# A change to a kernel

A Trainium2 kernel in raw Bass for eight cores. Each change is traced through the code before it is run; then its result is given, and at the end why.

## The inputs

From the reference program:

~~~python
D_MODEL = 1024
BATCH = 8
SEQ = 2048
DEPTH = 2
A_DILATION_PAIRS = ((128, 1), (512, 4), (2048, 16))
A_GROUPS = len(A_DILATION_PAIRS)
A_HEADS = 4
A_HEAD_DIM = 128
A_QK_WIDTH = A_GROUPS * A_HEADS * A_HEAD_DIM
A_OUT_WIDTH = A_HEADS * A_HEAD_DIM
A_BLOCK = 128
ROPE_THETA = 10000.0
NEG_INF = -1e30
B_WIDTH = 512
B_KERNEL = 31
C_WIDTH = D_MODEL
C_KERNEL = 3
FFN_HIDDEN = -(-8 * D_MODEL // (3 * 256)) * 256
PLE_DIM = 256
N_EVEN = (DEPTH + 1) // 2
N_ODD = DEPTH // 2
DN_ALPHA = float((2 * DEPTH) ** 0.25)
DN_BETA = float((8 * DEPTH) ** -0.25)
LN_EPS = 1e-5
EVEN_IN_WIDTH = 3 * A_QK_WIDTH + 2 * B_WIDTH
EVEN_OUT_WIDTH = A_OUT_WIDTH + B_WIDTH
kernel_name = "hybrid_dilated_attn_conformer_shortconv_deepnorm"
def setup_inputs(seed: int = 0) -> dict:
    key = jax.random.key(seed)
    ks = jax.random.split(key, 19)
    d = D_MODEL
    def nrm(k, shape, scale):
        return jax.random.normal(k, shape, jnp.float32) * scale
    return {
        "x": nrm(ks[0], (BATCH, SEQ, d), 1.0),
        "p": nrm(ks[1], (DEPTH, BATCH, SEQ, PLE_DIM), 1.0),
        "even_w_in": nrm(ks[2], (N_EVEN, d, EVEN_IN_WIDTH), d ** -0.5),
        "even_w_out": nrm(ks[3], (N_EVEN, EVEN_OUT_WIDTH, d), EVEN_OUT_WIDTH ** -0.5 * DN_BETA),
        "conf_conv_w": nrm(ks[4], (N_EVEN, B_KERNEL, B_WIDTH), B_KERNEL ** -0.5),
        "conf_conv_b": nrm(ks[5], (N_EVEN, B_WIDTH), 0.02),
        "conf_ln_g": 1.0 + nrm(ks[6], (N_EVEN, B_WIDTH), 0.02),
        "conf_ln_b": nrm(ks[7], (N_EVEN, B_WIDTH), 0.02),
        "odd_w_in": nrm(ks[8], (N_ODD, d, 3 * C_WIDTH), d ** -0.5),
        "odd_conv_w": nrm(ks[9], (N_ODD, C_KERNEL, C_WIDTH), C_KERNEL ** -0.5),
        "odd_w_out": nrm(ks[10], (N_ODD, C_WIDTH, d), C_WIDTH ** -0.5 * DN_BETA),
        "ln_mix_g": 1.0 + nrm(ks[11], (DEPTH, d), 0.02),
        "ln_mix_b": nrm(ks[12], (DEPTH, d), 0.02),
        "ln_ffn_g": 1.0 + nrm(ks[13], (DEPTH, d), 0.02),
        "ln_ffn_b": nrm(ks[14], (DEPTH, d), 0.02),
        "ffn_w_in": nrm(ks[15], (DEPTH, d, 2 * FFN_HIDDEN), d ** -0.5),
        "ffn_w_out": nrm(ks[16], (DEPTH, FFN_HIDDEN, d), FFN_HIDDEN ** -0.5 * DN_BETA),
        "ple_w_proj": nrm(ks[17], (DEPTH, PLE_DIM, d), PLE_DIM ** -0.5),
        "ple_w_gate": nrm(ks[18], (DEPTH, d, d), d ** -0.5),
    }
~~~

## The kernel

This version passes the check below. Parts that the changes do not touch are left out, as marked.

~~~python
import numpy as np
import concourse.bass as bass
import concourse.mybir as mybir
from concourse.bass_utils import run_bass_kernel_spmd
F32 = mybir.dt.float32
BF16 = mybir.dt.bfloat16
AF = mybir.ActivationFunctionType
ALU = mybir.AluOpType
T = 2048
D = 1024
NT = 16
FF = 2816
# ... lines 13 to 17 left out
K = 1024
BASE = 16512
R_A = BASE
R_B = R_A + 64 * K
R_C = R_B + 32 * K
R_C_SZ = 50 * K
R_W1 = R_C + R_C_SZ
RING = R_W1 + 16 * K
MISC = RING + 16 * K
# ... lines 27 to 72 left out
ms28 ms29 cast1 xt0 ms30 mb13 ms31 mb14 xt1 sq6 cast2 xt2 sq7 cast3 sq8 mb15 sq9 xt3 sq10 cast4 xt4 cast5 cast6 si0
# ... lines 74 to 109 left out
def listed(text):
    out = []
    for word in text.split():
        kind = word.rstrip("0123456789.")
        numbers = tuple(int(n) for n in word[len(kind):].split("."))
        out.append((kind, numbers if len(numbers) > 1 else numbers[0]))
# ... lines 116 to 118 left out
def build():
# ... lines 120 to 122 left out
    x_d = din("x", [T, D])
# ... lines 124 to 127 left out
    ewout_d = din("even_w_out", [128, 8, D])
# ... lines 129 to 135 left out
    owout_d = din("odd_w_out", [128, 8, D])
    lmg_d = din("ln_mix_g", [2, D])
    lmb_d = din("ln_mix_b", [2, D])
    lfg_d = din("ln_ffn_g", [2, D])
    lfb_d = din("ln_ffn_b", [2, D])
    fwin_d = din("ffn_w_in", [2, NF, 128, 8, 256])
    fwout_d = din("ffn_w_out", [2, 128, NF, D])
    pwp_d = din("ple_w_proj", [2, 128, 2, D])
    pwg_d = din("ple_w_gate", [2, 128, 8, D])
    rope_d = din("rope", [4, 64, 2, 512])
    out_d = nc.dram_tensor("out", [T, D], F32, kind="ExternalOutput").ap()
    scr = [nc.dram_tensor("scr%d" % hp, [T, 3 - hp, 256], F32, kind="Internal").ap() for hp in range(2)]
    xs = nc.dram_tensor("xs", [32, 128, D], BF16, kind="Internal").ap()
    scs = [nc.dram_tensor("scs%d" % hp, [2, T, 4], F32, kind="Internal").ap() for hp in range(2)]
    def sb(name, shape, dt, off):
        return nc.alloc_sbuf_tensor_at(name, list(shape), dt, offset=off)
    def sb2(name, shape, dt, off, step):
        return [sb("%s%d" % (name, i), shape, dt, off + i * step) for i in range(2)]
    x_tok = sb("x_tok", [128, NT, D], F32, R_A)
# ... lines 155 to 161 left out
    xf = [sb("xf0", [128, 8, 512], F32, R_A + 40 * K), sb("xf1", [128, 8, 512], F32, R_C + 16640)]
    wf = [sb("wf0", [128, 8, 256], F32, R_A + 56 * K), sb("wf1", [128, 8, 256], F32, R_C + 16640 + 16 * K)]
    Wglu = sb("Wglu", [128, 8, 1024], BF16, R_C)
    Zt = sb("Zt", [128, 64, 130], BF16, R_C)
    WmixE = sb("WmixE", [128, 8, D], BF16, R_C)
    Z = sb("Z", [128, 64, 16, 8], BF16, R_C + 16640)
    Zn = sb("Zn", [128, 16, 512], BF16, R_C)
    attnT = sb("attnT", [128, 4, T], BF16, R_C + 16640)
    th = sb("th", [128, 1024], F32, R_C + 16640 + 8 * K)
    yh = sb("yh", [128, 1024], F32, R_C + 16640 + 12 * K)
    L0 = sb2("La", [128, 3, 256], F32, R_C + 16640 + 8 * K, 3 * K)
    L0a = sb("La2", [128, 2, 256], F32, R_C + 16640 + 14 * K)
    Wt = sb2("Wt", [128, 8, 3, 128], BF16, R_C + 16640 + 16 * K, 6 * K)
    base = sb("base", [128, 384], BF16, R_C + 16640 + 28 * K)
    convT = sb("convT", [128, 4, T], BF16, R_C + 16640 + 16 * K)
    off_tail = R_C + 16640 + 32 * K
# ... lines 178 to 184 left out
    hTf = sb("hTf", [128, 4, T], BF16, R_C)
    hTq = sb("hTq", [128, 6, 512], BF16, R_C)
    ringx = sb2("ringx", [128, 8, 256], BF16, R_C + 8 * K, 4 * K)
    Wpg = sb("Wpg", [128, 8, D], BF16, R_C + 16 * K)
    Wpp = sb("Wpp", [128, 2, D], BF16, R_C + 32 * K)
    lnp2 = sb("lnp2", [128, 2, D], F32, R_C + 36 * K)
    sigt1 = sb("sigt1", [128, D], F32, R_C + 44 * K)
    yT = sb("yT", [128, 8, T], BF16, R_C)
    ub = sb2("ub", [128, 2 + T], F32, R_C + 32 * K, 8224)
    ube = [sb("ube0", [128, 2 + T], F32, R_W1 + 4 * K), sb("ube1", [128, 2 + T], F32, R_C + 8 * K - 32)]
    Wmix = sb("Wmix", [128, 8, D], BF16, R_W1)
    Wfo = sb2("Wfo", [128, 4, D], BF16, R_W1, 8 * K)
    ring = [sb("ring%d" % i, [128, 8, 256], BF16, RING + i * 4 * K) for i in range(4)]
    wqkv = ring + sb2("wx", [128, 8, 256], BF16, R_A + 32 * K, 4 * K)
    cursor = [MISC]
    def misc(name, shape, dt):
        n = int(np.prod(shape[1:])) * (4 if dt == F32 else 2)
        t_ = sb(name, shape, dt, cursor[0])
        cursor[0] += (n + 31) // 32 * 32
        return t_
    ident = misc("ident", [128, 128], BF16)
    identf = misc("identf", [128, 128], F32)
    dlt = misc("dlt", [128, 8], BF16)
    maskf = misc("maskf", [128, 256], F32)
    clg = misc("clg", [128, 4], F32)
    clb = misc("clb", [128, 4], F32)
    ocw = misc("ocw", [128, 8, 3], F32)
    off_dg0 = cursor[0]
    sgt = [misc("sgt%d" % i, [128, 512], F32) for i in range(2)]
    ctmp = [misc("ctmp%d" % i, [128, 512], F32) for i in range(2)]
    off_dg1 = cursor[0]
# ... lines 216 to 221 stand in the diff
    ccbB = sb("ccbB", [128, 512], F32, off_dg1)
    ext = sb2("ext", [128, 8, 256], BF16, off_dg1, 4 * K)
    L0b = sb("La3", [128, 256], F32, off_dg1)
# ... lines 225 to 231 stand in the diff
    L1 = [sb("Lb%d" % i, [128, 4, 2, 256], F32, R_A + o * K) for i, o in enumerate((8, 16, 40, 48))]
    cst = sb("cst", [128, 16, 6], F32, cursor[0] + 4 * K + 512)
# ... lines 234 to 239 stand in the diff
    mhalf, warm = mhalf2[:, 0:1], mhalf2[:, 1:2]
    ST = misc("ST", [128, 6, 16, 4], F32)
    assert cursor[0] <= 229376, cursor[0]
    PD = [nc.alloc_psum_tensor("pd%d" % i, [128, 1024], F32) for i in range(3)]
    PTB = [nc.alloc_psum_tensor("ptb%d" % i, [128, 1024], BF16) for i in range(2)]
    def half(i):
        return PD[i // 2][:, (i % 2) * 512:(i % 2) * 512 + 512]
    sem = nc.alloc_semaphore
    pool_const, dve_const, d_prm = sem("pool_const"), sem("dve_const"), sem("d_prm")
    d_ring = [sem("d_ring%d" % i) for i in range(4)]
    d_x = [sem("d_x%d" % i) for i in range(8)]
    d_xf = [[sem("d_xf%d%d" % (b, i)) for i in range(4)] for b in range(2)]
    d_wf, act_cx, dve_cw = [sem("d_wf%d" % i) for i in range(6)], sem("act_cx"), sem("dve_cw")
    d_rope = [(sem("d_rope0"), 32), (sem("d_rope1"), 16), (d_wf[0], 32), (d_wf[1], 32)]
    act_rc = sem("act_rc")
# ... lines 255 to 270 left out
    d_wmix, d_lnp1, d_lnp1b, d_lnp2 = sem("d_wmix"), sem("d_lnp1"), sem("d_lnp1b"), sem("d_lnp2")
# ... lines 272 to 274 left out
    act_cast1, pe_tr1, act_xT1 = sem("act_cast1"), sem("pe_tr1"), sem("act_xT1")
    d_wfo = [sem("d_wfo%d" % i) for i in range(2)]
    d_rx = [sem("d_rx%d" % i) for i in range(2)]
    d_ple = sem("d_ple")
    pe_fi, act_silu, dve_h = sem("pe_fi"), sem("act_silu"), sem("dve_h")
    pe_fo, dve_acc, dve_bn2, dve_mv2 = sem("pe_fo"), sem("dve_acc"), sem("dve_bn2"), sem("dve_mv2")
    pool_rs2, dve_xg2, dve_aff2, dve_x3 = sem("pool_rs2"), sem("dve_xg2"), sem("dve_aff2"), sem("dve_x3")
    act_cast2, dve_x2T = sem("act_cast2"), sem("dve_x2T")
    d_xs, d_xb = ([sem("d_%s%d" % (n, i)) for i in range(2)] for n in ("xs", "xb"))
    d_p = [sem("d_p%d" % i) for i in range(2)]
    pe_gate, act_sig, pe_proj, dve_sig = sem("pe_gate"), sem("act_sig"), sem("pe_proj"), sem("dve_sig")
    act_cast3, pe_tr3, act_xT3 = sem("act_cast3"), sem("pe_tr3"), sem("act_xT3")
    d_out = [sem("d_out%d" % i) for i in range(4)]
    dve_ub0, pe_ob, pe_oc, pe_oh = sem("dve_ub0"), sem("pe_ob"), sem("pe_oc"), sem("pe_oh")
    d_ext = [sem("d_ext%d" % i) for i in range(2)]
# ... lines 290 to 295 stand in the diff
    PE_ORDER, ACT_ORDER, DVE_ORDER, POOL_ORDER, SP_ORDER = orders()
    LEAD = [(u % 4, u // 4) for u in range(16)]
    AMID = {8: 0, 10: 1, 12: 2, 14: 3}
    def end_units(s):
        n = s - NT + 4
        return [n] if NT <= s < NT + 4 else []
    def layer_order(l):
        if l == 0:
            out = [{"oc": ("mo", v, 0)}.get(k) or ("in",) + LEAD[v] for k, v in PE_ORDER if k in ("oc", "in")]
        else:
            out = []
            for s in range(NT + 8):
                if s < NT:
                    out.append(("mo", s, 0))
                    if s in AMID:
                        out.append(("in",) + LEAD[AMID[s]])
                out += [("in",) + LEAD[n] for n in end_units(s)]
                if s >= 3 and s - 3 < NT:
                    out.append(("tr1", s - 3, 0))
            out += [("in",) + LEAD[n] for n in range(8, 16)]
        for pi in range(4):
            if pi:
                out += [("in", f, tc) for f in range(*FG[pi]) for tc in range(4)]
            out += [("out", pi, t) for t in range(NT)]
        for c in range(5):
            q = c - 1
            if c < 4:
                for f in range(*FG[4]):
                    out.append(("in", f, c))
                    if q >= 0 and f >= 18:
                        out.append(("tr2", 4 * q + f - 18, 0))
                    if l == 0 and c >= 2 and f in (16, 20, 21):
                        out.append(("tr3", 4 * (q - 1) + {16: 1, 20: 2, 21: 3}[f], 0))
# ... lines 329 to 336 stand in the diff
                t = 4 * q + i
                if l == 1 and t == NT - 1:
# ... lines 339 to 353 stand in the diff
    TURNS = [[u for u in o if u[0][:2] != "tr"] for o in ORDER]
    SCORED = sum(k == "oc" or k == "in" for k, v in PE_ORDER[:PE_ORDER.index(("s", 47))])
    def pairs_of(turns, late, first):
        pairs, held = {}, [(first + i) % 3 for i in range(3)]
        for i, u in enumerate(turns):
            p = next(p for p in held if p != 2 or i >= late)
            held.remove(p)
            held.append(p)
            pairs[u] = p
        return pairs
    PAIR = [pairs_of(TURNS[0], SCORED, 0)]
    PAIR.append(pairs_of(TURNS[1], 0, (PAIR[0]["odb", 0, 3] + 72) % 3))
    FORMER = [{u: next((w for w in t[:i][::-1] if PAIR[l][w] == PAIR[l][u]), None) for i, u in enumerate(t)} for l, t in
              enumerate(TURNS)]
    ODD0 = PAIR[0]["odb", 0, 3]
# ... lines 369 to 371 left out
    def freed(l, u):
# ... lines 373 to 376 left out
            return dve_h, 88 * l + IN_NO[a, b] + 1
        if kind == "out":
            return dve_acc, 80 * l + 16 * a + b + 1
        if kind == "gate":
            return act_sig, 16 * l + a + 1
        if kind == "proj":
            return dve_sig, 16 * l + a + 1
        return (dve_u if kind == "od" else dve_y), OD_NO[a, b] + 1
    def odd_half(n, w):
        return half((2 * ODD0 + 3 * (n - 8) + w) % 6)
    def hidden_tile(l, f, tc):
        i = LEAD.index((f, tc)) if f < 4 else 16
        if i < 4:
            return pT[i // 2][:, i % 2, :]
        if l == 0 and i < 8:
# ... lines 392 to 397 stand in the diff
        if 20 <= k < 28:
            return pe_ob, 32 if k == 27 else 24 if k >= 24 else 16 if k == 23 else 8
        l = int(k >= 28)
        return pe_fi, 88 * l + max(IN_NO[k - FK[l], tc] for tc in range(4)) + 1
    def h_done(l, pi, tc):
        return 88 * l + max(IN_NO[f, tc] for f in range(*FG[pi])) + 1
    BANK0 = [u for u in PE_ORDER if u[0] in ("z", "cb", "mb", "t")]
    BEFORE = dict(zip(BANK0[1:], BANK0))
    def rows_of(m):
        hp, t = divmod(m, 16)
        if hp:
            return [Uk[t // 2][:, t % 2, :], L1[t // 4][:, t % 4, 0, :], L1[t // 4][:, t % 4, 1, :]], d_l1[t // 4], 16
        if t % 3 == 2:
            return [L0a[:, 0, :], L0a[:, 1, :], L0b[:]], d_l0[2], 32 * (t // 3 + 1)
        return [L0[t % 3][:, g, :] for g in range(3)], d_l0[t % 3], 16 * (t // 3 + 1)
# ... lines 413 to 431 left out
    def tensor_program(pe):
# ... lines 433 to 687 left out
        def odd_back(t):
# ... lines 689 to 693 left out
            transpose_tile(castd[t % 2], 1, 8).then_inc(pe_tr3, 1)
# ... lines 695 to 742 left out
        def layer_tail(l):
# ... lines 744 to 746 left out
            for kind, a, b in ORDER[l][32 * (1 - l):]:
# ... lines 748 to 751 left out
                elif kind == "tr2":
                    continue
                elif kind == "tr3":
                    odd_back(a)
                elif kind == "mo":
                    t = a
                    if t % 4 == 0:
                        pe.wait_ge(dve_y, 29 + t // 4)
                    if t < 3:
                        pe.wait_ge(dve_u, (31, 32, 32)[t])
                        pe.wait_ge(dve_y, (29, 31, 32)[t])
# ... lines 763 to 770 left out
                elif kind == "out":
# ... lines 772 to 780 left out
                    elif t % 4 == 0:
                        pe.wait_ge(dve_h, h_done(l, pi, t // 4))
                    turns = [(hf, ff) for hf in range(2) for ff in range(nf)]
                    if fresh:
                        turns = [(hf, ff) for hf in range(2) for ff in range(5)] + [(0, 5), (1, 5)]
                    for hf, ff in turns:
                        if fresh and (hf, ff) == (0, 5):
                            pe.wait_ge(dve_h, h_done(l, pi, t // 4))
                        ht = hidden_tile(l, FG[pi][0] + ff, t // 4)[:, t % 4 * 128:(t % 4 + 1) * 128]
                        wo = Wfo[pi % 2][:, ff, :] if pi < 4 else Wfo[ff // 4][:, ff % 4, :]
                        mm = pe.matmul(bank[:, hf * 512:(hf + 1) * 512], lhsT=ht, rhs=wo[:, hf * 512:(hf + 1) * 512],
                                       start=(ff == 0), stop=(ff == nf - 1))
                    mm.then_inc(pe_fo, 1)
                elif kind == "gate":
                    t = a
# ... lines 796 to 802 stand in the diff
                                           rhs=Wpg[:, c, hf * 512:(hf + 1) * 512], start=(c == 0), stop=(c == 7))
                        if l == 1 and t == NT - 1:
                            mm.then_inc(pe_gate, 1)
                    if l == 0 or t < NT - 1:
                        mm.then_inc(pe_gate, 1)
                elif kind == "proj":
                    t = a
                    q = t // 4
                    pe.wait_ge(d_p[q % 2], 16 * (2 * l + q // 2 + 1))
                    for hf in range(2):
                        for c in range(2):
                            mm = pe.matmul(bank[:, hf * 512:(hf + 1) * 512],
                                           lhsT=pT[q % 2][:, c, (t % 4) * 128:(t % 4 + 1) * 128],
                                           rhs=Wpp[:, c, hf * 512:(hf + 1) * 512], start=(c == 0), stop=(c == 1))
                    mm.then_inc(pe_proj, 1)
                elif kind == "od":
# ... lines 819 to 823 left out
                elif kind == "odb":
                    j, tc = a, b
                    odd_third(2, OD_NO[j, tc], j, tc, bank[:, 0:512]).then_inc(pe_ob, 1)
        def short_conv_rest():
            for n in range(8, 32):
                j, tc = divmod(n, 4)
                if n == 8:
                    pe.wait_ge(dve_y, 7)
# ... lines 832 to 834 left out
                if n == 9:
                    pe.wait_ge(dve_y, 8)
# ... lines 837 to 839 left out
                else:
                    pe.wait_ge(dve_y, max(n - 1, 8))
                odd_third(2, n, j, tc, odd_half(n, 2)).then_inc(pe_ob, 1)
# ... lines 843 to 852 left out
    def scalar_program(act):
# ... lines 854 to 954 left out
        def even_mixer():
# ... lines 956 to 963 left out
            for kind, v in ACT_ORDER:
# ... lines 965 to 998 left out
                elif kind == "xt":
# ... lines 1000 to 1008 left out
        def squares(l, t):
# ... lines 1010 to 1013 left out
            act.activation(out=xT[:, :, t * 128:(t + 1) * 128], in_=x_tok[:, t, :].rearrange("p (c n) -> p c n", c=8),
                           func=AF.Square, bias=mv[:, t, 3:4], accum_out=mv[:, t, 1:2]).then_inc(act_ln1, 1)
        def cast1(l, t):
# ... lines 1017 to 1020 left out
            elif l:
                act.wait_ge(dve_x2T, 15 + t)
# ... lines 1023 to 1027 left out
        def xT3_move(t):
            act.wait_ge(pe_tr3, t + 1)
            act.activation(out=xT[:, :, t * 128:(t + 1) * 128], in_=PTB[1][:].rearrange("p (c n) -> p c n", c=8),
                           func=AF.Copy).then_inc(act_xT3, 1)
# ... lines 1032 to 1042 left out
        def cast2(l, t):
            n, dst = 16 * l + t, gate_tile(l, t)
            act.wait_ge(dve_aff2, n + 1)
            if l == 0 and t >= 12:
                act.wait_ge(dve_x2T, t - 1)
            elif t >= 4:
                act.wait_ge(dve_x2T, n - 3)
            elif t < 2:
                act.wait_ge(pe_tr1, 16 * l + 15 + t)
            else:
                act.wait_ge(dve_aff1, 16 * l + 16)
            act.activation(out=dst[:], in_=x_tok[:, t, :], func=AF.Copy).then_inc(act_cast2, 1)
            act.wait_ge(act_cast2, n + 1)
            if n >= 2:
                act.wait_ge(d_xs[t % 2], 16 * (n // 2))
            act.dma_start(out=xs[n], in_=dst[:]).then_inc(d_xs[t % 2], 16)
        def cast3(t):
            act.wait_ge(dve_x3, t + 1)
            if t >= 2:
                act.wait_ge(pe_tr3, t - 1)
# ... lines 1063 to 1068 left out
        def sigmoid(l, t):
            act.wait_ge(pe_gate, 16 * l + t + 1)
            if t >= 2:
                act.wait_ge(dve_x3, 16 * l + t - 1)
            if l == 1 and t == NT - 1:
                for hf in range(2):
                    act.wait_ge(pe_gate, 32 + hf)
# ... lines 1076 to 1080 left out
        def odd_early(j2, tc):
            odd_copy(OD_NO[j2, tc], PD[PAIR[0]["od", j2, tc]][:, 0:512])
        def embedding(l):
            for c in range(5):
                q = c - 1
                if c < 4:
                    for f in range(*FG[4]):
                        if l == 0 and q >= 1:
                            if f in (18, 19):
                                cast3(4 * (q - 1) + f - 16)
                            if f in (16, 17):
                                xT3_move(4 * (q - 1) + f - 16)
                        silu(l, f, c)
                        if q >= 0 and 17 <= f < 21:
                            cast2(l, 4 * q + f - 17)
                        if l == 0 and q >= 1 and f >= 20:
# ... lines 1097 to 1130 stand in the diff
        even_mixer()
        for l in range(2):
            if l == 1:
                for s in range(NT + 8):
                    norm_slot(s)
                for n in range(8, 16):
                    silu(1, *LEAD[n])
            for kind, a, b in MAIN:
                if kind == "in":
                    silu(l, a, b)
            embedding(l)
            if l == 0:
                for n in range(8, 32):
                    odd_copy(n, odd_half(n, 0))
    def vector_program(dve):
        def rope(n, i, part):
# ... lines 1147 to 1156 left out
            dve.tensor_tensor(out=rt1[:, part, :], in0=bank, in1=rcs[:, 0, cs], op=ALU.mult)
            if part == 0:
                dve.tensor_tensor(out=rt2[:, 1, :], in0=bank, in1=rcs[:, 1, cs], op=ALU.mult).then_inc(dve_rope, 1)
            else:
                dve.scalar_tensor_tensor(out=rt2[:, 0, :], in0=bank, scalar=-1.0, in1=rcs[:, 1, cs], op0=ALU.mult,
                                         op1=ALU.mult).then_inc(dve_rope, 1)
        def masked(a):
# ... lines 1164 to 1173 left out
            for hs, n, bs, m in parts:
                d = dve.scalar_tensor_tensor(out=sS[a % 2][:, hs, 0:m], in0=sc[:, hs, 0:m], scalar=-SCALE,
                                             in1=maskf[:, 256 - m:256].unsqueeze(1).broadcast_to([128, n, m]),
                                             op0=ALU.mult, op1=ALU.add)
# ... lines 1178 to 1184 left out
        def merge_weights(batch):
# ... lines 1186 to 1198 left out
            dve.tensor_tensor(out=MW[:, sl, 1:3, :], in0=mmin[:, sl].unsqueeze(2).broadcast_to(two), in1=STL[:, sl, :, 2:4],
                              op=ALU.subtract).then_inc(dve_md, 1)
        def merge_sums(batch):
# ... lines 1202 to 1208 left out
            dve.tensor_tensor(out=mden[:, sl, 0, :], in0=MW[:, sl, 0, :], in1=src[0][:, :, 0:2], op=ALU.mult)
            dve.tensor_tensor(out=mden[:, sl, 1:3, :], in0=MW[:, sl, 1:3, :], in1=STL[:, sl, :, 0:2], op=ALU.mult).then_inc(dve_mk, 1)
# ... lines 1211 to 1216 left out
            dve.tensor_tensor(out=MW[:, sl], in0=MW[:, sl], in1=msum[:, sl].unsqueeze(2).broadcast_to([128, t1 - t0, 3, 2]),
                              op=ALU.mult).then_inc(dve_mw, 1)
        def merge(m):
# ... lines 1220 to 1224 left out
            for h in range(2):
                acc = L[0][:, h * 128:(h + 1) * 128]
                d = dve.scalar_tensor_tensor(out=acc, in0=L[1][:, h * 128:(h + 1) * 128], scalar=MW[:, t, 1, h:h + 1], in1=acc,
                                             op0=ALU.mult, op1=ALU.add)
# ... lines 1229 to 1232 left out
            for h in range(2):
                d = dve.scalar_tensor_tensor(out=ao[m % 4][:, h * 128:(h + 1) * 128], in0=L[2][:, h * 128:(h + 1) * 128],
                                             scalar=MW[:, t, 2, h:h + 1], in1=L[0][:, h * 128:(h + 1) * 128],
                                             op0=ALU.mult, op1=ALU.add)
            d.then_inc(dve_mg, 1)
        def gated(b):
            dve.wait_ge(act_glu, b + 1)
            dve.scalar_tensor_tensor(out=Z[:, :, b, :], in0=sgg[b % 2][:].rearrange("p (g c) -> p g c", c=8), scalar=1.0,
                                     in1=PD[b % 2][:, 0:512].rearrange("p (g c) -> p g c", c=8), op0=ALU.add,
                                     op1=ALU.mult).then_inc(dve_glu, 1)
# ... lines 1243 to 1246 left out
        def conv_move(c):
            dve.wait_ge(pe_conv, c + 1)
            sl = slice(64 * c, 64 * c + 64)
            dve.tensor_tensor(out=Z[:, 8 * c:8 * c + 8],
                              in0=PD[2][:].rearrange("p (g a c) -> p g a c", g=8, a=16),
                              in1=ccbB[:, sl].rearrange("p (g c) -> p g c", g=8).unsqueeze(2).broadcast_to([128, 8, 16, 8]),
                              op=ALU.add).then_inc(dve_yc, 1)
        def conv_statistics(i):
# ... lines 1255 to 1259 left out
            for a in range(4 * i, 4 * i + 4):
                dve.bn_aggr(out=mv[:, a, 0:2], in_=cst[:, a, :]).then_inc(dve_cmv, 1)
        def conv_norm(i):
            if i == 0:
                dve.wait_ge(pool_crs, 2)
            for a in range(4 * i, 4 * i + 4):
                dve.tensor_scalar(out=Zn[:, a, :].rearrange("p (g c) -> p g c", c=8), in0=Z[:, :, a, :], scalar1=mv[:, a, 2:3],
                                  scalar2=mv[:, a, 3:4], op0=ALU.mult, op1=ALU.add).then_inc(dve_cz, 1)
        def conv_product(b):
            ah, j = BACK[b]
            dve.wait_ge(act_cs, b + 1)
            dve.scalar_tensor_tensor(out=convT[:, j, :].rearrange("p (u a) -> p u a", a=16)[:, :, 8 * ah:8 * ah + 8],
                                     in0=th[:].rearrange("p (u a) -> p u a", a=8), scalar=1.0,
                                     in1=yh[:].rearrange("p (u a) -> p u a", a=8), op0=ALU.add, op1=ALU.mult).then_inc(dve_cp, 1)
# ... lines 1274 to 1336 left out
                    affine1(0, v)
                elif kind == "hi":
                    hidden(0, *LEAD[v])
        def statistics(t, ready, n):
            dve.wait_ge(ready, n)
            st = stt[t % 2]
            dve.bn_stats(out=st[:, 0, :], in_=x_tok[:, t, 0:512])
            return dve.bn_stats(out=st[:, 1, :], in_=x_tok[:, t, 512:1024])
        def affine1(l, t):
            n, xt = 16 * l + t, x_tok[:, t, :]
            if t == 0:
                dve.wait_ge(d_lnp1, 16 * (l + 1))
                dve.wait_ge(d_lnp1b, 16 * (l + 1))
            dve.wait_ge(act_ln1, n + 1)
            dve.scalar_tensor_tensor(out=xt, in0=xt, scalar=mv[:, t, 3:4], in1=lnp1g[l][:], op0=ALU.add,
# ... lines 1352 to 1358 stand in the diff
            dve.wait_ge(dve_mv2, 16 * l + t + 1)
            dve.scalar_tensor_tensor(out=xt, in0=xt, scalar=mv[:, t, 0:1], in1=lnp2[:, 0, :], op0=ALU.subtract,
                                     op1=ALU.mult).then_inc(dve_xg2, 1)
        def shift2(l, t):
            xt = x_tok[:, t, :]
            dve.wait_ge(pool_rs2, 16 * l + t + 1)
            dve.wait_ge(dve_xg2, 16 * l + t + 1)
            dve.scalar_tensor_tensor(out=xt, in0=xt, scalar=mv[:, t, 2:3], in1=lnp2[:, 1, :], op0=ALU.mult,
                                     op1=ALU.add).then_inc(dve_aff2, 1)
        def hidden(l, f, tc):
            n = 88 * l + IN_NO[f, tc]
            pi = next(i for i, (f0, f1) in enumerate(FG) if f0 <= f < f1)
            dve.wait_ge(act_silu, n + 1)
            ht = hidden_tile(l, f, tc)
            if pi == 4 and f == 16:
                dve.wait_ge(pe_fo, 80 * l + 64 + 4 * tc)
            elif pi > 0 and f == FG[pi][0]:
                dve.wait_ge(pe_fo, 80 * l + 16 * (pi - 1) + 4 * tc + 4)
# ... lines 1377 to 1380 left out
            dve.tensor_tensor(out=ht, in0=PD[PAIR[l]["in", f, tc]][:, 512:1024], in1=sgt[n % 2][:],
                              op=ALU.mult).then_inc(dve_h, 1)
        def accumulate(l, pi, t):
            n = 80 * l + 16 * pi + t
            xt = x_tok[:, t, :]
            bank = PD[PAIR[l]["out", pi, t]]
            dve.wait_ge(pe_fo, n + 1)
            if pi == 0:
                dve.wait_ge(dve_aff1, 16 * l + t + 1)
                dve.wait_ge(act_cast1, 16 * l + t + 1)
                dve.scalar_tensor_tensor(out=xt, in0=xt, scalar=ALPHA, in1=bank[:], op0=ALU.mult,
                                         op1=ALU.add).then_inc(dve_acc, 1)
            else:
                dve.wait_ge(dve_acc, n - 15)
                dve.tensor_tensor(out=xt, in0=xt, in1=bank[:], op=ALU.add).then_inc(dve_acc, 1)
        def residual(l, t):
            n = 16 * l + t
            xt = x_tok[:, t, :]
# ... lines 1399 to 1401 left out
            dve.scalar_tensor_tensor(out=xt, in0=xt, scalar=ALPHA, in1=PD[PAIR[l]["mo", t, 0]][:], op0=ALU.mult, op1=ALU.add,
                                     accum_out=mv[:, t, 0:1]).then_inc(dve_res, 1)
            dve.wait_ge(dve_res, n + 1)
            dve.tensor_scalar_mul(out=mv[:, t, 3:4], in0=mv[:, t, 0:1], scalar1=-1.0 / D).then_inc(dve_mv1, 1)
# ... lines 1406 to 1414 left out
        def sig_mult(l, t):
            n = 16 * l + t
            dve.wait_ge(pe_proj, n + 1)
            parts = [slice(0, 512), slice(512, D)] if n == 31 else [slice(0, D)]
            for k, sl in enumerate(parts):
                dve.wait_ge(act_sig, n + 1 + k)
                dve.tensor_tensor(out=sigt[t % 2][:, sl], in0=PD[PAIR[l]["proj", t, 0]][:, sl], in1=sigt[t % 2][:, sl],
                                  op=ALU.mult).then_inc(dve_sig, 1)
                dve.wait_ge(dve_sig, n + 1 + k)
                dve.tensor_tensor(out=x_tok[:, t, sl], in0=x_tok[:, t, sl], in1=sigt[t % 2][:, sl],
                                  op=ALU.add).then_inc(dve_x3, 1)
        def odd_unit(n, j, tc, bank_h, bank_b):
# ... lines 1427 to 1429 left out
            dve.wait_ge(act_oc, n + 1)
            dve.tensor_tensor(out=u[:, 2 + a:514 + a], in0=bank_h, in1=sgt[n % 2][:], op=ALU.mult).then_inc(dve_u, 1)
            dve.wait_ge(dve_u, n + 1)
            dve.tensor_scalar_mul(out=ct[:], in0=u[:, 2 + a:514 + a], scalar1=ocw[:, j, 2:3]).then_inc(dve_ct, 1)
            dve.wait_ge(dve_ct, 3 * n + 1)
            dve.scalar_tensor_tensor(out=ct[:], in0=u[:, 1 + a:513 + a], scalar=ocw[:, j, 1:2], in1=ct[:],
                                     op0=ALU.mult, op1=ALU.add).then_inc(dve_ct, 1)
            dve.wait_ge(dve_ct, 3 * n + 2)
            dve.scalar_tensor_tensor(out=ct[:], in0=u[:, a:512 + a], scalar=ocw[:, j, 0:1], in1=ct[:],
                                     op0=ALU.mult, op1=ALU.add).then_inc(dve_ct, 1)
            dve.wait_ge(dve_ct, 3 * n + 3)
            dve.wait_ge(pe_ob, n + 1)
            dve.tensor_tensor(out=yT[:, j, tc * 512:(tc + 1) * 512], in0=bank_b, in1=ct[:], op=ALU.mult).then_inc(dve_y, 1)
        def odd_early(j2, tc):
            odd_unit(OD_NO[j2, tc], j2, tc, PD[PAIR[0]["od", j2, tc]][:, 512:1024], PD[PAIR[0]["odb", j2, tc]][:, 0:512])
# ... lines 1445 to 1455 stand in the diff
            dve.wait_ge(d_lnp2, 32 * (l + 1))
            for c in range(5):
                q = c - 1
                if c < 4:
                    for f in range(*FG[4]):
                        hidden(l, f, c)
                        if q >= 0 and f < 20:
                            shift2(l, 4 * q + f - 16)
                        if q >= 0 and f >= 20:
                            turn(l, 4 * q + f - 20)
                    for i in range(4):
                        a = 4 * c + i
                        accumulate(l, 4, a)
# ... lines 1469 to 1474 stand in the diff
                    for i in range(2):
                        dve.memset(ube[i][:, 0:2], 0.0).then_inc(dve_ub0, 1)
                    dve.wait_ge(dve_ub0, 2)
                    odd_early(0, 0)
                    turn(0, 12)
                    odd_early(1, 0)
                    turn(0, 13)
# ... lines 1482 to 1489 stand in the diff
                    if 0 < c < 4:
                        if i < 2:
                            gain2(l, 4 * c + i + 2)
                    if c == 3:
                        shift2(l, 4 * c + i)
            if l == 0:
                odd_early(0, 2)
                odd_early(1, 2)
                odd_early(0, 3)
                odd_early(1, 3)
        even_mixer()
        for l in range(2):
            if l == 1:
                for s in range(NT + 8):
                    norm_slot(s)
# ... lines 1505 to 1507 left out
                if kind == "in":
                    hidden(l, a, b)
                else:
                    accumulate(l, a, b)
            embedding(l)
            if l == 0:
                dve.wait_ge(dve_x3, 16)
                for i in range(2):
                    dve.memset(ub[i][:, 0:2], 0.0).then_inc(dve_ub0, 1)
                dve.wait_ge(dve_ub0, 4)
                for n in range(8, 32):
                    odd_unit(n, n // 4, n % 4, odd_half(n, 1), odd_half(n, 2))
    def gpsimd_program(pool):
        def load_piece(k):
            if k >= 4:
# ... lines 1523 to 1528 stand in the diff
        def load_unit(n, w):
            if n == 1:
                for i in range(2, 4):
                    pool.wait_ge(d_xf[1][i], 48)
            else:
                pool.wait_ge(pe_q, 16 * (n - 1))
                pool.wait_ge(pe_v, 8 * (n - 1))
            pool.dma_start(out=wqkv[3 * (n % 2) + w][:], in_=ewin_d[n, w]).then_inc((d_wq, d_wk, d_wv)[w][n % 2], 16)
        def load_wt(c):
            if c == 0:
                pool.wait_ge(dve_cw, 7)
                pool.wait_ge(act_cw, 1)
            if c >= 2:
                pool.wait_ge(pe_conv, c - 1)
# ... lines 1543 to 1547 left out
        def expand(c, h):
# ... lines 1549 to 1552 left out
            pool.tensor_tensor(out=Wt[1][:, 4 * h:4 * h + 4].rearrange("p g s (a c) -> p (g s a) c", c=8),
                               in0=base[:, 192 * h:192 * h + 192].unsqueeze(2).broadcast_to([128, 192, 8]),
                               in1=dlt[:].unsqueeze(1).broadcast_to([128, 192, 8]), op=ALU.mult).then_inc(pool_wt, 1)
# ... lines 1556 to 1562 left out
        def scales(tiles, ready, value, eps, done, n):
            r, m, k = mv[:, tiles, 2], mv[:, tiles, 3], tiles.stop - tiles.start
            pool.wait_ge(ready, value)
            pool.tensor_scalar(out=r, in0=mv[:, tiles, 1], scalar1=eps, scalar2=None, op0=ALU.add)
            pool.tensor_scalar(out=m, in0=mv[:, tiles, 0], scalar1=-1.0, scalar2=None, op0=ALU.mult).then_inc(pool_ve, 1)
            pool.wait_ge(pool_ve, len(scaled) + 1)
            scaled.append(n)
            pool.tensor_tensor(out=r, in0=r, in1=mhalf[:].broadcast_to([128, k]), op=ALU.pow).then_inc(done, 1)
            pool.wait_ge(done, 2 * n + 1)
            pool.tensor_tensor(out=m, in0=m, in1=r, op=ALU.mult).then_inc(done, 1)
# ... lines 1573 to 1585 left out
        def load_wmix():
            pool.wait_ge(pe_proj, 16)
            pool.wait_ge(dve_y, 8)
            pool.dma_start(out=Wmix[:], in_=owout_d).then_inc(d_wmix, 16)
        def load_wfo(l, pi):
# ... lines 1591 to 1593 left out
            else:
                pool.wait_ge(pe_fo, 80 * l + 16 * (pi - 1))
# ... lines 1596 to 1598 left out
        def load_last(l):
            pool.wait_ge(pe_fo, 80 * l + 64)
# ... lines 1601 to 1607 left out
        def load_ext(o):
            e = (o - 4) % 3
            if o < 6:
                pool.wait_ge(pe_gate, 16)
            else:
                pool.wait_ge(pe_ob, 16)
            pool.dma_start(out=ext[e][:], in_=owin_d[o]).then_inc(d_ext[e], 16)
        def scale1(l, t):
            r = mv[:, t, 2:3]
            pool.wait_ge(act_ln1, 16 * l + t + 1)
            pool.tensor_scalar(out=r, in0=mv[:, t, 1:2], scalar1=1.0 / D, scalar2=EPS, op0=ALU.mult,
                               op1=ALU.add).then_inc(pool_ve, 1)
            pool.wait_ge(pool_ve, len(scaled) + 1)
            scaled.append(t)
            pool.tensor_tensor(out=r, in0=r, in1=mhalf[:], op=ALU.pow).then_inc(pool_rs1, 1)
        def scale2(l, t):
            r = mv[:, t, 2:3]
            pool.wait_ge(dve_mv2, 16 * l + t + 1)
            pool.tensor_scalar(out=r, in0=mv[:, t, 1:2], scalar1=EPS, scalar2=None, op0=ALU.add).then_inc(pool_ve, 1)
            pool.wait_ge(pool_ve, len(scaled) + 1)
            scaled.append(t)
# ... lines 1629 to 1691 left out
    def sync_program(sp):
# ... lines 1693 to 1717 left out
        sp.dma_start(out=ccbB[:], in_=ccb_d.broadcast_to([128, 512])).then_inc(d_prm, 16)
# ... lines 1719 to 1785 left out
        def store(t):
            sp.wait_ge(dve_x3, 16 + t + 1)
            if t >= 4:
                sp.wait_ge(d_out[t % 4], 16 * (t // 4))
            sp.dma_start(out=out_d[t * 128:(t + 1) * 128, :], in_=x_tok[:, t, :]).then_inc(d_out[t % 4], 16)
        for kind, v in SP_ORDER:
            if kind == "su":
                store_u(v)
            elif kind == "ls":
                load_statistics(v)
            elif kind == "ll":
                load_rows(v)
            elif kind == "lx":
                load_x(v)
            elif kind == "lp":
                if v == 0:
                    for i in range(2):
                        sp.wait_ge(d_u[i], 32 * len(range(i, 40, 3)))
# ... lines 1804 to 1815 stand in the diff
                    sp.dma_start(out=lnp2[:, 0, :], in_=lfg_d[l:l + 1, :].broadcast_to([128, D])).then_inc(d_lnp2, 16)
                    sp.dma_start(out=lnp2[:, 1, :], in_=lfb_d[l:l + 1, :].broadcast_to([128, D])).then_inc(d_lnp2, 16)
                elif kind == "tr2":
                    back(l, a)
                elif kind == "proj" and l == 1 and a >= 2:
                    store(a - 2)
        store(14)
        for hf in range(2):
            sl = slice(hf * 512, (hf + 1) * 512)
            sp.wait_ge(dve_x3, 32 + hf)
            sp.dma_start(out=out_d[1920:2048, sl], in_=x_tok[:, 15, sl]).then_inc(d_out[3], 16)
        for i in range(4):
            sp.wait_ge(d_out[i], 80 if i == 3 else 64)
    with nc.Block() as block:
        block.tensor(tensor_program)
# ... lines 1831 to 1852 left out
def _even_columns(w):
    qk = w[:, :3072].reshape(D, 2, 6, 2, 2, 64).transpose(0, 1, 2, 4, 3, 5).reshape(D, 3072)
# ... lines 1855 to 1865 left out
def make_in_maps(inputs):
# ... lines 1867 to 1870 left out
    fw = f(inputs["ffn_w_in"]).reshape(2, D, 2, NF, 128).transpose(0, 1, 3, 2, 4).reshape(2, D, 2 * FF)
# ... lines 1872 to 1897 left out
    for b in range(8):
# ... lines 1899 to 1902 left out
        maps.append(m)
# ... lines 1904 to 1912 left out
~~~

## The check

Each version is built for the chip and then run in the instruction-level simulator with its race detector on. The run must end, and the outputs must be finite and agree with the reference within bounds. A version can fail by a data race, a semaphore race, a deadlock, NaN or inf, wrong values, a read of memory that it has not written, or a refusal by the build. The simulator fills memory that was never written with NaN and refuses most reads of bytes that still belong to an earlier tile. The race detector takes semaphore waits and drains, with what follows from them, as order. Queue order serves between TensorE's matmuls and transposes, except in the row-tile case below; on another engine it does not order a compute instruction's write after an earlier compute instruction's read, whatever the distance. It also counts as data races, when nothing orders them, two engines on one PSUM bank and 32-partition quadrant, reads included; two matmuls from different row tiles of one tiling mode into one bank and quadrant; and two Pool instructions in which different Q7 cores both read or both write the same 16 partitions, the cores being counted from each operand's start partition. A wait on an engine's compute instruction covers its earlier compute instructions. Most reads of SBUF or PSUM bytes last written under another tensor's name are refused, padding included.

## Change 1, to the kernel above

~~~diff
--- before.py
+++ after.py
@@ -216,6 +216,7 @@
     castt = [misc("castt%d" % i, [128, D], BF16) for i in range(2)]
     castg = castt + [sb("castg%d" % i, [128, D], BF16, off_dg0 + (4 + 2 * i) * K) for i in range(2)]
     x2T = [misc("x2T%d" % i, [128, 8, 128], BF16) for i in range(2)]
+    x2Tc = sb("x2Tc", [128, 8, 128], BF16, R_C + 6 * K)
     dlt32 = sb("dlt32", [128, 8], F32, off_dg0)
     Pb = sb2("Pb", [128, 1024], BF16, off_dg0, 2 * K)
     sS = [sb("sS0", [128, 4, 256], F32, off_dg0 + 4 * K), sb("sS1", [128, 4, 256], F32, off_dg1 + 4 * K)]
@@ -225,7 +226,7 @@
     pT = [misc("pT%d" % i, [128, 2, 512], BF16) for i in range(2)]
     PTt = sb2("PTt", [128, 1024], BF16, cursor[0] - 4 * K, 2 * K)
     lnp1g = [sb("lnp1g0", [128, D], F32, cursor[0]), sb("lnp1g1", [128, D], F32, off_dg1 + 4 * K)]
-    lnp1b = sb("lnp1b", [128, D], F32, off_dg0 + 4 * K)
+    lnp1b = [sb("lnp1b0", [128, D], F32, off_dg0 + 4 * K), sb("lnp1b1", [128, D], F32, cursor[0])]
     Ust = sb2("Ust", [128, 2, 256], F32, cursor[0], 2 * K) + [sb("Ust2", [128, 2, 256], F32, off_dg1 + 2 * K)]
     ao = [ao0] + [sb("ao%d" % i, [128, 256], BF16, cursor[0] + 4 * K + (0, 992, 1504)[i - 1]) for i in (1, 2, 3)]
     wfk = [sb("wfk%d" % i, [128, 4, 256], F32, o + 4 * K) for i, o in enumerate((off_dg0, off_dg1))]
@@ -234,6 +235,7 @@
     mden = sb("mden", [128, NT, 3, 2], F32, cursor[0] + 4 * K + 512)
     sigt = [misc("sigt0", [128, D], F32), sigt1]
     castd = [sb("castd0", [128, D], BF16, R_C + 48 * K), misc("castd1", [128, D], BF16)]
+    x2Td = [sb("x2Td0", [128, 8, 128], BF16, R_C + 48 * K), sb("x2Td1", [128, 8, 128], BF16, cursor[0] - 2 * K)]
     stt = [misc("stt%d" % i, [128, 2, 6], F32) for i in range(2)]
     mv = misc("mv", [128, NT, 4], F32)
     mhalf2 = misc("mhalf", [128, 2], F32)
@@ -290,6 +292,7 @@
     act_oc, dve_u, dve_ct, dve_y = sem("act_oc"), sem("dve_u"), sem("dve_ct"), sem("dve_y")
     pieces = [fwin_d[0][f] for f in range(NF - 2)]
     ODD_RING = {0: 20, 1: 21, 2: 22, 3: 23, 6: 24, 7: 25, 8: 26, 9: 27}
+    ODD_AT = len(pieces)
     pieces += [owin_d[o] for o in ODD_RING] + [fwin_d[1][f] for f in range(NF - 2)]
     FK = (0, 28)
     landed = [16 * (k // 4 + 1) for k in range(len(pieces))]
@@ -329,8 +332,8 @@
                 for i in range(4):
                     out.append(("out", 4, 4 * c + i))
             elif l == 0:
-                out += [("tr3", 9, 0), ("od", 0, 0), ("odb", 0, 0), ("tr3", 10, 0), ("tr2", 12, 0), ("od", 1, 0), ("odb", 1, 0),
-                        ("tr3", 11, 0), ("tr2", 13, 0)]
+                out += [("od", 0, 0), ("odb", 0, 0), ("tr3", 9, 0), ("tr2", 12, 0), ("od", 1, 0), ("odb", 1, 0),
+                        ("tr3", 10, 0), ("tr2", 13, 0)]
             if q < 0:
                 continue
             for i in range(4):
@@ -339,15 +342,19 @@
                     out += [("proj", t, 0), ("gate", t, 0)]
                     continue
                 out.append(("gate", t, 0))
-                if c == 4 and i < 2 or l == 1 and c == 3 and i >= 2:
+                if l == 0 and c == 4 and i < 2:
                     out.append(("tr2", t + 2, 0))
+                if l == 1 and c == 3:
+                    out.append(("tr2", t + 4, 0))
                 out.append(("proj", t, 0))
                 if l == 0 and i == 3:
                     out.append(("tr3", 4 * q, 0))
                 if l == 0 and c == 4 and i < 2:
                     out += [("od", i, 1), ("odb", i, 1)]
+                    if i == 0:
+                        out.append(("tr3", 11, 0))
         if l == 0:
-            out += [("od", 0, 2), ("odb", 0, 2), ("tr3", 13, 0), ("od", 1, 2), ("odb", 1, 2), ("tr3", 14, 0), ("tr3", 15, 0),
+            out += [("od", 0, 2), ("tr3", 13, 0), ("odb", 0, 2), ("tr3", 14, 0), ("od", 1, 2), ("tr3", 15, 0), ("odb", 1, 2),
                     ("od", 0, 3), ("odb", 0, 3), ("od", 1, 3), ("odb", 1, 3)]
         return out
     ORDER = [layer_order(0), layer_order(1)]
@@ -392,6 +399,10 @@
             return x2T[i // 2 - 2][:, 4 * (i % 2):4 * (i % 2) + 4, :].rearrange("p c n -> p (c n)")
         pi = next(i for i, (f0, f1) in enumerate(FG) if f0 <= f < f1)
         return hTf[:, f - FG[pi][0], tc * 512:(tc + 1) * 512] if pi < 4 else hTq[:, f - 16, :]
+    def turned_tile(l, t):
+        if l:
+            return (x2T + x2Td)[t % 4]
+        return (x2T + [x2Tc])[t % 3] if t < 12 else x2T[t % 2]
     def gate_tile(l, t):
         return castg[t % 2 if l == 0 and t >= 12 else t % 4]
     def piece_used(k):
@@ -796,7 +807,7 @@
                     if t == 0:
                         pe.wait_ge(d_ple, 32 * (l + 1))
                     pe.wait_ge(dve_x2T, o + t + 1)
-                    pairs = x2T[t % 2][:].rearrange("p c n -> p (c n)").rearrange("p (c n w) -> p c n w", c=4, w=2)
+                    pairs = turned_tile(l, t)[:].rearrange("p c n -> p (c n)").rearrange("p (c n w) -> p c n w", c=4, w=2)
                     for hf in range(2):
                         for c in range(8):
                             mm = pe.matmul(bank[:, hf * 512:(hf + 1) * 512], lhsT=pairs[:, c // 2, :, c % 2],
@@ -1097,34 +1108,36 @@
                             xT3_move(4 * (q - 1) + f - 18)
                 elif l == 0:
                     xT3_move(8)
-                    xT3_move(9)
+                    cast2(l, 12)
                     cast3(10)
                     odd_early(0, 0)
+                    cast2(l, 13)
+                    xT3_move(9)
                     cast3(11)
-                    cast2(l, 12)
+                    odd_early(1, 0)
                     xT3_move(10)
-                    odd_early(1, 0)
-                    cast2(l, 13)
-                    xT3_move(11)
                 for i in range(4):
                     t = 4 * q + i
                     if q >= 0:
-                        ahead = c == 4 and i < 2 or l == 1 and c == 3 and i >= 2
-                        if ahead:
+                        if l == 0 and c == 4 and i < 2:
                             cast2(l, t + 2)
                         sigmoid(l, t)
+                        if l == 1 and c == 3:
+                            cast2(l, t + 4)
                         if l == 0 and i >= 2:
                             cast3(t - 2)
                         if l == 0 and c == 4 and i < 2:
                             odd_early(i, 1)
+                            if i == 0:
+                                xT3_move(11)
             if l == 0:
                 xT3_move(12)
                 cast3(14)
                 odd_early(0, 2)
                 xT3_move(13)
                 cast3(15)
+                xT3_move(14)
                 odd_early(1, 2)
-                xT3_move(14)
                 xT3_move(15)
                 odd_early(0, 3)
                 odd_early(1, 3)
@@ -1352,7 +1365,7 @@
                                      op1=ALU.mult).then_inc(dve_xg1, 1)
             dve.wait_ge(pool_rs1, n + 1)
             dve.wait_ge(dve_xg1, n + 1)
-            dve.scalar_tensor_tensor(out=xt, in0=xt, scalar=mv[:, t, 2:3], in1=lnp1b[:], op0=ALU.mult,
+            dve.scalar_tensor_tensor(out=xt, in0=xt, scalar=mv[:, t, 2:3], in1=lnp1b[l][:], op0=ALU.mult,
                                      op1=ALU.add).then_inc(dve_aff1, 1)
         def gain2(l, t):
             xt = x_tok[:, t, :]
@@ -1445,11 +1458,15 @@
         def turn(l, t):
             n = 16 * l + t
             dve.wait_ge(d_xb[t % 2], 64 * (n // 2 + 1))
-            if n >= 2:
-                dve.wait_ge(pe_gate, n - 1)
-            else:
-                dve.wait_ge(pe_fo, 16)
-            dve.transpose(out=x2T[t % 2][:].bitcast(F32).rearrange("p c n -> p (c n)").rearrange("p (c a i) -> p a c i", c=4, a=4),
+            if l:
+                dve.wait_ge(pe_gate, max(n - 3, 16))
+                if t < 4:
+                    dve.wait_ge(pe_tr3, 16)
+            elif t < 3:
+                dve.wait_ge(pe_fo, 64)
+            else:
+                dve.wait_ge(pe_gate, t - 2 if t < 14 else t - 1)
+            dve.transpose(out=turned_tile(l, t)[:].bitcast(F32).rearrange("p c n -> p (c n)").rearrange("p (c a i) -> p a c i", c=4, a=4),
                           in_=gate_tile(l, t)[:].bitcast(F32).rearrange("p (a c j) -> p a c j", a=4, c=4)).then_inc(dve_x2T, 1)
         def embedding(l):
             o = 16 * l
@@ -1469,6 +1486,10 @@
                         statistics(a, dve_acc, 80 * l + 64 + a + 1).then_inc(dve_bn2, 1)
                         dve.wait_ge(dve_bn2, o + a + 1)
                         dve.bn_aggr(out=mv[:, a, 0:2], in_=stt[a % 2][:]).then_inc(dve_mv2, 1)
+                    if q >= 0:
+                        turn(l, 4 * q + 2)
+                        if l == 1:
+                            turn(l, 4 * q + 3)
                     for i in range(4 if c == 0 else 2):
                         gain2(l, 4 * c + i)
                 elif l == 0:
@@ -1482,8 +1503,10 @@
                 for i in range(4):
                     t = 4 * q + i
                     if q >= 0:
+                        if l == 0 and c < 4 and i == 0:
+                            turn(l, t + 3)
                         sig_mult(l, t)
-                        if i < 2 or l == 1 and c == 3:
+                        if c == 4 and i < 2 or l == 1 and c == 3 and i >= 2:
                             turn(l, t + 2)
                         if l == 0 and c == 4 and i < 2:
                             odd_early(i, 1)
@@ -1523,6 +1546,8 @@
                 s, v = piece_used(k - 4)
                 pool.wait_ge(s, v)
                 pool.wait_ge(d_ring[k % 4], landed[k - 4])
+                if k == ODD_AT:
+                    pool.wait_ge(dve_x2T, 10)
             else:
                 pool.wait_ge(pe_q, 96)
             pool.dma_start(out=ring[k % 4][:], in_=pieces[k]).then_inc(d_ring[k % 4], 16)
@@ -1804,12 +1829,12 @@
                     sp.dma_start(out=lnp1g[0][:], in_=lmg_d[0:1, :].broadcast_to([128, D])).then_inc(d_lnp1, 16)
                 else:
                     sp.wait_ge(act_exp, 188)
-                    sp.dma_start(out=lnp1b[:], in_=lmb_d[0:1, :].broadcast_to([128, D])).then_inc(d_lnp1b, 16)
+                    sp.dma_start(out=lnp1b[0][:], in_=lmb_d[0:1, :].broadcast_to([128, D])).then_inc(d_lnp1b, 16)
         for l in range(2):
             if l == 1:
-                sp.wait_ge(dve_y, 32)
+                sp.wait_ge(dve_x3, 16)
                 sp.dma_start(out=lnp1g[1][:], in_=lmg_d[1:2, :].broadcast_to([128, D])).then_inc(d_lnp1, 16)
-                sp.dma_start(out=lnp1b[:], in_=lmb_d[1:2, :].broadcast_to([128, D])).then_inc(d_lnp1b, 16)
+                sp.dma_start(out=lnp1b[1][:], in_=lmb_d[1:2, :].broadcast_to([128, D])).then_inc(d_lnp1b, 16)
             for kind, a, b in ORDER[l][32 * (1 - l):]:
                 if (kind, a, b) == ("out", 0, 0):
                     sp.wait_ge(pe_mo, 16 * (l + 1))
~~~

### Trace

Step 1. Hunks in order.
- New tensor `x2Tc` at R_C+6K, 2048 bytes.
- `lnp1b` becomes a list: entry 0 stays at off_dg0+4K, entry 1 sits at `cursor[0]` after `pT`.
- `x2Td[0]` at R_C+48K; `x2Td[1]` at cursor-2K, after `castd1`.
- `ODD_AT` = 20.
- `layer_order`: tr2, tr3, od and odb turns are moved.
- `turned_tile`: a rotation of 3 in layer 0 (t<12), of 2 for t≥12, of 4 in layer 1. The gate reads it.
- Scalar `embedding`: `cast2`, `xT3_move` and `odd_early` are reordered.
- `affine1` reads `lnp1b[l]`.
- `turn`: new waits and a new destination; new call places in vector `embedding`.
- Pool `load_piece`: an extra wait `dve_x2T, 10` at k=20.
- SP: `lnp1b[0]` and `lnp1b[1]` loads; the layer-1 wait goes from `dve_y, 32` to `dve_x3, 16`.

Step 2. Addresses. MISC = 16512 + 178*1024 = 198784. ident 256, identf 512, dlt 32, maskf 1024, clg 32, clb 32 and ocw 96 give off_dg0 = 200768. Two `sgt` and two `ctmp`, 2048 each, give off_dg1 = 208960. `castt` takes 208960..213056, `x2T` 213056..217152, `pT` 217152..221248. So `lnp1g0`, `lnp1b1` and `sigt0` all lie at 221248..225344, and `castd1` at 225344..227392, where `x2Td1` also lies. No new misc allocation was added, so the cursor and its assert are unchanged.

Step 3. Is `x2Tc` (R_C+6K..8K) free? `hTq` is 6*512*2 = 6144 bytes and ends at 6K; `ringx` starts at 8K. `hTf` covers 16K and is last read by pass pi=3. The first `x2Tc` write is turn(0,2), which waits `pe_fo, 64`, all 64 outputs of passes 0 to 3. That closes the start. At the other end, `ube1` starts at R_C+8K-32, and its memset writes bytes of `x2Tc`. That memset comes after `sig_mult(0, 11)`, which waits `pe_proj` 12. proj 11 follows gate 11 on PE, so the last `x2Tc` reader (11%3=2) has finished. `yT` row 1, tc 2 and 3 (6K..8K) comes later still.

Step 4. Layer-0 tile rotation. t=3 reuses t=0's tile and waits gate ≥1; t=5 reuses t=2's and waits 3; t=11 reuses t=8's and waits 9. t=12 uses x2T[0], held last by t=9 (9%3=0), and waits 10: exactly enough. t=13 uses x2T[1], held by t=10, and waits 11. t=14 takes the else-branch value 13, which covers t=12; t=15 waits 14, which covers t=13. All of these hold.

Step 5. Layer-1 rotation of 4. n=16..19 wait max(n-3,16)=16, plus `pe_tr3, 16` for `castd`'s bytes, which `transpose_tile(castd...)` read. t=4 has n=20 and waits 17, i.e. gate of t=0 done. t=15 has n=31 and waits 28, the gate of t=11. This fits the rotation of 4. `lnp1g1` shares x2T's bytes in layer 1, and its readers are this same DVE's `affine1` calls, from norm slots before `embedding(1)`; cast2's wait on `dve_aff2` and the later `d_xb` wait stand between them and the turns.

Step 6. Pool at k=20 waits for ten turns. Can this lock? Turns 0..11 run before column c=4; od(0,0), the first user of piece 20, stands in c=4. Turn 9's inputs need layer-0 pieces only, k<20, all earlier in the Pool order. No cycle appears in the printed lines.

Step 7. PE and ACT orders at c=4: PE has od 0 0, odb, tr3 9, tr2 12, od 1 0, odb, tr3 10. ACT has xT3_move(8), cast2(12), cast3(10), odd_early(0,0), cast2(13), xT3_move(9), cast3(11), odd_early(1,0), xT3_move(10). cast3(11) needs `pe_tr3` ≥10, i.e. tr3 9, which PE issues before od(1,0). tr3 10 stands after odb(1,0), and xT3_move(10) follows odd_early(1,0). tr3 11 follows odb(0,1), and xT3_move(11) follows odd_early(0,1). These agree. The handshakes inside `odd_back` are left out.

Step 8. The weakened SP wait. The printed lines are `sp.wait_ge(dve_x3, 16)`, then `sp.dma_start(out=lnp1g[1][:], ...)` and the load of `lnp1b[1]`. For `lnp1b[1]` (221248, sigt0's bytes): `sigt[0]` was last used in layer 0 by `sig_mult(0, 14)`, whose read is before the `dve_x3` increment 15, so count 16 covers it. The scalar engine's write of that tile precedes it through `act_sig`. `lnp1g0` was read by layer 0's affines, far earlier. This half closes by `dve_x3, 16`.

Step 9. For `lnp1g[1]`: it lies at off_dg1+4K = 213056..217152. Who else owns these bytes after layer 0's residual additions? `x2T` does, and gate 15 is done by then, since sig_mult 15 waits on proj 15 and `act_sig`. The other owner is `ext = sb2("ext", [128, 8, 256], BF16, off_dg1, 4 * K)`. One `ext` is 8*256*2 = 4096 bytes, so `ext[1]` is at off_dg1+4K, 213056..217152: the same 4096 bytes exactly.

Step 10. When is `ext[1]` alive? `ODD_RING` holds o = 0..3 and 6..9, leaving o = 4, 5, 10, 11 for `load_ext`. e=(o-4)%3 gives 0, 1, 0, 1. So o=5 and o=11 are loaded into `ext[1]`. For o=5 the Pool waits `pe_gate, 16`; for o=11 it waits `pe_ob, 16`. The release counts in `piece_used` (8 for o=0..2, 16 for o=3, 24 for o=6..8, 32 for o=9) show three pieces per pair of j, so o=5 serves units 8..15 and o=11 units 24..31. All of these run in `short_conv_rest`, up to `pe_ob` 32. The body of `odd_third` is left out, but the two DMA writes are printed.

Step 11. Is the SP write ordered with them? The old wait `dve_y, 32` came after every unit's final product, each of which waits `pe_ob, n + 1`, so all reads and loads of `ext` were behind it. The new wait, `dve_x3` 16, is met by sig_mult(0,15). On DVE that precedes odd_early(0,2), (1,2), (0,3), (1,3) and units 8..31. At that time o=5 has only been released by `pe_gate` 16: its DMA may be in flight or landed, and nothing links its completion `d_ext[1]` to SP. For o=11 the load waits on `pe_ob` 16, and nothing in it waits on `d_lnp1`. In `ORDER[0]` the printed SP branches have no od or odb wait, and `back`, though left out, serves only tr2, whose last entry is t=15, ahead of unit 8. So nothing can order the lnp1g1 DMA after units 8..31.

Step 12. Consequence. `ext[1]` (o=5) and `lnp1g1` are written by two DMAs on different queues with no order between them. The Trainium skill's DMA page says only the completion semaphore orders DMAs. The tensor reads of `ext[1]` are also unordered with the SP write. If both happened to land in a lucky order, the o=11 load would still overwrite the gain row before layer 1's `affine1` reads it.

Step 13. Weighing. Tile rotations, turn orders and `lnp1b[1]` hold in the printed lines. The early `lnp1g[1]` load does not: it meets live `ext[1]` on every schedule. Wrong values or a read under another name could follow, but the unordered pair of writes is met first. The forecast is a data race on 213056..217152 between the `lnp1g[1]` DMA and `ext[1]`'s load and reads.

Verdict before the run: it fails with a data race (chance of passing: 4 in 100).

### Result

The version failed with a data race.

~~~text
RaceCondition: Single-core race (core 0)
WRITE(lnp1g1_142) without proper synchronization with prior op WRITE(ext1_135) that updates d_ext1 to 16, but this WRITE only waited on d_ext1 >= 0. Both are SDMA packets (numbered per (queue, engine) ring, over the whole run, in the order their producers registered them): prior is packets on SWDGE queue 0 (qPoolDynamic) engines 0,1,2,3,4,5,6,7,8,9,10,11,12,13,14,15 (#66 on engine 0); current is packets on HWDGE queue of SP (qSPDynamicHW) engines 0,1,2,3,4,5,6,7,8,9,10,11,12,13,14,15 (#230 on engine 0): different DMA queues, and nothing but a waited semaphore orders packets across queues. Reme [cut]
Prior Instruction I-17446 :  PL DMACopy out=[dt.bfloat16@ext1_135_set:[[2048, 128], [1, 2048]]] in=[dt.float32@odd_w_in_set+1310720:[[2048, 128], [1, 2048]]] queue=qPoolDynamic mode=Copy oob_is_err=True cce_op=AluOpType.bypass single_packet=False ant_dge_precooked=False  update:S[d_ext1]+=16
Current Instruction I-18096 :  SP DMACopy out=[dt.float32@lnp1g1_142_set:[[1024, 128], [1, 1024]]] in=[dt.float32@ln_mix_g_set+1024:[[0, 128], [1, 1024]]] queue=qSPDynamicHW mode=Copy oob_is_err=True cce_op=AluOpType.bypass single_packet=False ant_dge_precooked=True  update:S[d_lnp1]+=16
~~~

## Trying a fix

Steps 9 to 11 already found this fault: `lnp1g1` and `ext1` share 213056..217152, and SP DMA I-18096 waited on no `d_ext1` count, although Pool DMA I-17446 raises it to 16. `lnp1g[1]` needs the end of every `ext` use, `dve_y` 32; `lnp1b[1]`, closed by step 8, keeps its early load.

~~~diff
--- before.py
+++ after.py
@@ -1834,6 +1834,7 @@
             if l == 1:
                 sp.wait_ge(dve_x3, 16)
+                sp.dma_start(out=lnp1b[1][:], in_=lmb_d[1:2, :].broadcast_to([128, D])).then_inc(d_lnp1b, 16)
+                sp.wait_ge(dve_y, 32)
                 sp.dma_start(out=lnp1g[1][:], in_=lmg_d[1:2, :].broadcast_to([128, D])).then_inc(d_lnp1, 16)
-                sp.dma_start(out=lnp1b[1][:], in_=lmb_d[1:2, :].broadcast_to([128, D])).then_inc(d_lnp1b, 16)
             for kind, a, b in ORDER[l][32 * (1 - l):]:
                 if (kind, a, b) == ("out", 0, 0):
~~~

Count 32 of `dve_y` follows the last `pe_ob` wait, so both loads of `ext[1]` and their matmul reads lie before the gain DMA. The bias DMA still starts at `dve_x3` 16, after `sigt[0]` is last read. No address or total changes, and `affine1` waits on each parameter's own semaphore. The remaining risk is a second fault in the new layer-1 rotation or the left-out body of `back`, which the first race hid; the printed orders make that unlikely. Chance of passing: 85 in 100.

The patched version passed the check.

The run confirms that the late gain load closes the race and that no second fault stops the check; the patched version was not run on a chip. It cures the fault by restoring the earlier order for one load, and gives up only that load's early start. `dve_y` 32 also waits for the last unit's product, which does not read `ext`. The `d_ext` waits that link both fills to `dve_y` 32 are left out; that the fills are ordered is shown by the passing run, not by the printed lines. No run tested a hunk alone.

## Why change 1 failed

The deciding rule, from the Trainium skill's DMA page, is that the order between a DMA and an earlier DMA's write comes from a wait on completion. The two writes here also run on different queues, and nothing that SP waited on covered the fill of `ext[1]`.

Before the change `dve_y` 32 followed the last `pe_ob` wait. It thus stood behind the tensor reads and, likely, the tensor program's `d_ext` waits, whose lines are left out.

A chip would be harmed too: mixed bytes can reach units 8 to 15, and the o=11 load can overwrite the gain row before layer 1 reads it (not run).

The trace in hindsight. The forecast before the first run was right. Steps 9 to 11 decided it and hold. Recounting the addresses from 198784 to 227392, the rotation waits and the release counts gives the same values.

Step 10 inferred the units served by each piece from the `piece_used` counts, as `odd_third` is left out. Steps 7 and 11 rested partly on the left-out `odd_back` and `back`.

No second fault was named. The patched version passes with the tile rotations, turn orders and early `lnp1b[1]` load kept, which settles those doubts for the simulator only.

To carry over. When a DMA into reused SBUF bytes is moved earlier by a weaker wait, list every tensor placed at that address by offset and size, and check that the new wait follows the last fill and last read of each that is used before the DMA, and that each one used later is ordered after the DMA and its readers. A wait that frees one neighbour's bytes says nothing about the other load moved along with it.
